# A change to a kernel

A Trainium2 kernel in raw Bass. Each change is traced through the code before it is run; then its result is given, and at the end why.

## The inputs

From the reference program:

~~~python
D_MODEL = 2048
BATCH = 1
SEQ = 256
DEPTH = 1
GRID_W = 64
CTX_LEN = 256
EPS = 1e-6
MLA_HEADS = 8
MLA_NOPE = 128
MLA_ROPE = 64
MLA_V = 128
MLA_Q_RANK = 512
MLA_KV_RANK = 512
MLA_SCALE = (MLA_NOPE + MLA_ROPE) ** -0.5
ROPE_BASE = 10000.0
NA_HEADS = 4
NA_HEAD_DIM = 128
NA_KH = 8
NA_KW = 16
NA_SCALE = NA_HEAD_DIM ** -0.5
FN_GROUPS = 4
FN_CH = 128
MLA_WIDTH = MLA_HEADS * MLA_V
NA_WIDTH = NA_HEADS * NA_HEAD_DIM
FN_WIDTH = FN_GROUPS * FN_CH
MIX_WIDTH = MLA_WIDTH + NA_WIDTH + FN_WIDTH
IN_SPLITS = (MLA_Q_RANK, MLA_KV_RANK, MLA_ROPE, NA_WIDTH, NA_WIDTH, NA_WIDTH, FN_WIDTH)
IN_COLS = sum(IN_SPLITS)
D_FF = 5632
CONV_W = 3
Q_BLOCK = 128
HEAD_DIM = 64
A_Q_HEADS = 16
A_KV_HEADS = 4
A_GROUP = A_Q_HEADS // A_KV_HEADS
WINDOW = 128
B_HEADS = 16
BLOCK = 128
D_FF_2 = ((8 * D_MODEL // 3 + 255) // 256) * 256
A_Q_W = A_Q_HEADS * HEAD_DIM
A_KV_W = A_KV_HEADS * HEAD_DIM
B_W = B_HEADS * HEAD_DIM
IN_WIDTH = sum(IN_SPLITS_2)
_drawn_inputs = setup_inputs
def setup_inputs(seed=0):
    out = dict(first_inputs(seed))
    for name, value in second_inputs(seed + 1).items():
        if name != "x":
            out[name + "_2"] = value
    return out
def setup_inputs(seed=0):
    import zlib
    import numpy as np
    out = dict(_drawn_inputs(seed))
    spreads = {}
    factors = {'g_attn': 7.577,
     'g_ffn': 3.292,
     'g_q': 8.0,
     'g_kv': 8.0,
     'na_rpb': 8.0,
     'conv_b': 4.058,
     'norm_mix_g_2': 5.144,
     'sink_logits_2': 17.777,
     'norm_ffn_g_2': 4.065,
     'norm_final_g_2': 7.653}
    for name, (base, spread) in spreads.items():
        noise = np.random.default_rng([zlib.crc32(name.encode()), seed]).standard_normal(out[name].shape)
        drawn = base * np.exp(spread * noise) if base else spread * noise
        out[name] = __import__('jax').numpy.asarray(drawn.astype(out[name].dtype))
    for name, factor in factors.items():
        out[name] = (out[name] * factor).astype(out[name].dtype)
    return out
~~~

## The kernel

This version passes the check below. Parts that the changes do not touch are left out, as marked.

~~~python
from contextlib import ExitStack
import numpy as np
import concourse.bass as bass
from concourse import mybir
F32 = mybir.dt.float32
F32R = mybir.dt.float32r
ALU = mybir.AluOpType
ACT = mybir.ActivationFunctionType
AX_X = mybir.AxisListType.X
P = 128
D = 2048
T = 256
KT = D // P
FF = 5632
FT = FF // P
# ... lines 16 to 19 left out
DEEP = 4
CH = 1024
GW = 512
# ... lines 23 to 30 left out
MLA_H, NOPE, ROPE, VD, RANK = 8, 128, 64, 128, 512
RT = RANK // P
MLA_SCALE = (NOPE + ROPE) ** -0.5
NA_H, NA_ROWS, GRID_W, NA_KH, NA_KW = 4, 4, 64, 8, 16
NA_SCALE = 128 ** -0.5
FN_G = 4
HEADS = MLA_H + NA_H
# ... lines 38 to 44 left out
for _name, _n in (("b_first", 4 * KT), ("b_late", 4 * KT), ("g_attn", KT), ("g_ffn", KT),
                  ("g_q", RT), ("g_kv", RT), ("conv_w", 3 * 2 * FT), ("conv_b", 2 * FT),
# ... lines 47 to 55 left out
for _s, _n in (("kn", CPG), ("vn", CPG), ("uqn", 4), ("uqr", 2), ("ukn", 4), ("ukv", 4), ("f", CPG), ("qn", CPG),
               ("out", 4 * CPG), ("up", 22 * CPG), ("down", 2 * FT),
               ("qa", 2 * CPG), ("kva", CPG), ("qkb", 4 * CPG), ("vb", 2 * CPG), ("gates", 4 * KT),
               ("bra", 16), ("brb", 16), ("out2", 4 * CPG), ("up2", 22 * CPG), ("down2", 2 * FT)):
# ... lines 60 to 65 left out
for _s, _per in (("kn", 2), ("vn", 2), ("ukn", 2), ("ukv", 2), ("qn", 2), ("f", 2)):
    for _i in range(2 if _s == "kn" else 0, sum(q[0] == _s for q in CHUNKS)):
        EXTRA[AT[(_s, _i)]] = _per + (_s == "vn" and 1 <= _i <= 4)
# ... lines 69 to 86 left out
    for _ in range(EXTRA.get(_c, 0)):
# ... lines 88 to 90 left out
PLACE = [_p % (RR + DEEP) if _p < N_DEEP else (_p - N_DEEP) % RR for _p in range(len(SEQ))]
# ... lines 92 to 105 left out
OM_HI_STEP = {12: 0, 14: 2, 15: 1, 18: 3}
OM_LO_STEP = {12: 0, 14: 2, 18: 3}
OM_ORDER = {0: 1, 2: 2, 1: 3, 3: 4}
SUMS = {}
N_SUMS = 0
for _s, _n in (("out", 12), ("up", 88), ("down", 16), ("qa", 8), ("kva", 2), ("qkb", 16),
               ("gates", 2 * KT), ("bra", 16), ("out2", 16), ("up2", 88), ("down2", 16)):
    SUMS[_s] = N_SUMS
    N_SUMS += _n
BY_TOKEN = 3
GATE_SLOTS = [(2, 1, 1, 1, 1)] * 5 + [(2, 2, 1, 1, 1)] * 4 + [(2, 0, 0, 0, 4)]
GATE_AT = [[sum(map(sum, GATE_SLOTS[:i])) + sum(GATE_SLOTS[i][:k]) for k in range(6)] for i in range(PAIRS + 2)]
assert GATE_AT[-1][-1] == 4 * KT
ROWS = {}
N_ROWS = 0
for _s, _n in (("kva", 2), ("vb", 4)):
    ROWS[_s] = N_ROWS
    N_ROWS += _n
NORM = {}
# ... lines 125 to 128 left out
def host_tables():
# ... lines 130 to 135 left out
    for half, where in enumerate((pos // GRID_W, pos % GRID_W)):
        for i in range(n):
            a, b = half * 2 * n + i, half * 2 * n + n + i
# ... lines 139 to 169 left out
def two_blocks(nc, stream, cvec_d, c_bc_d, vecs_d, xc_d, x_d, rpb, w_fnet, base_tab, rope_tab, dft_tab, na_mask,
               stick_tab, dist_tab, g_bc_d, out_d):
    ctx = ExitStack()
    with ctx:
        def sem(name):
            return ctx.enter_context(nc.semaphore(name))
        top = [-(-nc.sbuf_base // 32) * 32]
        def place(name, shape, dt=F32, at=None):
            size = 4 * int(np.prod(shape[1:]))
            if at is None:
                at = top[0]
                top[0] += -(-size // 32) * 32
            assert at + size <= nc.sbuf_usable_end, (name, at + size - nc.sbuf_usable_end)
            return nc.alloc_sbuf_tensor_at(name, shape, dt, offset=at), at
        K1 = 1024
        raw, _ = place("raw", [P, RR, CH])
        first_mod, _ = place("first_mod", [P, KT, 4])
        first_gain, _ = place("first_gain", [P, KT, 2])
        hi, _ = place("hi", [P, R, CH], F32R)
        lo, _ = place("lo", [P, R, CH], F32R)
        x, home = place("x", [P, KT, T])
        tmp, tmp_at = place("tmp", [P, 4, T])
        base, _ = place("base", [P, 2 * P + 3])
        ident, ones, pick, eps0 = base[:, 0:P], base[:, P:2 * P], base[:, 2 * P:2 * P + 2], base[:, 2 * P + 2:2 * P + 3]
        vecs, _ = place("vecs", [P, NV])
        cvec, _ = place("cvec", [P, 2, KT])
        csil, csil_at = place("csil", [P, KT, QUAD])
        mrows, _ = place("mrows", [P, 2, 2 * P])
        late_part, _ = place("late_part", [P, 4 * KT, 2])
        late, _ = place("late", [P, 4 * KT])
        ffn_gain, _ = place("ffn_gain", [P, KT])
        mix_gain, _ = place("mix_gain", [P, KT])
        mask, _ = place("mask", [P, GRID_W])
        std, std_at = place("std", [P, T])
        rinv, _ = place("rinv", [P, 2, T])
        small, _ = place("small", [P, 8 * 24])
        rope, rope_at = place("rope", [P, 2 * T + P])
        cos, sin, rot = rope[:, 0:T], rope[:, T:2 * T], rope[:, 2 * T:2 * T + P]
        top[0] += (32 - top[0]) % 128
# ... lines 209 to 248 stand in the diff
        va, _ = place("va", [P, 2, A_KV * HD], at=reg + 10 * K1)
        qkb, _ = place("qkb", [P, 2 * PAIRS, T], at=reg + 12 * K1)
        vb, _ = place("vb", [P, 2, B_H * HD], at=reg + 28 * K1)
        gates, _ = place("gates", [P, 2 * KT, T], at=reg + 36 * K1)
        W3 = 3 * P
        sa, _ = place("sa", [P, 2, 2, W3], at=reg + 68 * K1)
        saT, _ = place("saT", [P, 2, 2, W3], at=reg + 74 * K1)
        sp_, _ = place("sp_", [P, 2, 2, W3], at=reg + 80 * K1)
        sp_lo, _ = place("sp_lo", [P, 2, 2, W3], F32R, reg + 80 * K1)
        sp_hi, _ = place("sp_hi", [P, 2, W3], F32R, csil_at)
        tri_ones, _ = place("tri_ones", [P, 2 * P], F32R, csil_at + 3 * K1)
        zb, _ = place("zb", [P, 3, 2, W3], at=reg + 86 * K1)
        lnb, _ = place("lnb", [P, 2, W3], at=tmp_at)
# ... lines 262 to 271 stand in the diff
        def vec(name, i=0, n=1):
            o = VEC[name][0] + i
            return vecs[:, o:o + n]
        def half(bank, i):
            return ps[:, bank, i * T:(i + 1) * T]
        def by_two(v):
            return v.rearrange("p (s t) -> p s t", s=2)
        def o2_of(kt):
            return oq[:, kt] if kt < 4 else pair[:, kt]
        def o2_pair(t, part):
            return oq[:, 2 * t:2 * t + 2, part, :] if t < 2 else pair[:, 2 * t:2 * t + 2, part, :]
        def knope(h):
            return holes[:, KT + 2 * h:KT + 2 * h + 2, 1, :]
        def v_of(k, h):
            return holes[:, 4 * k + h // 2, 1, (h % 2) * VD:(h % 2 + 1) * VD]
        landed = [sem(f"landed{i}") for i in range(RR + DEEP)]
        s_c_base, s_vecs, s_cbc_rope = sem("c_base_landed"), sem("vecs_landed"), sem("cbc_rope_landed")
        s_xc = [sem(f"xc_landed{i}") for i in range(4)]
        s_dft, s_bias, s_tables2 = sem("dft_landed"), sem("bias_landed"), sem("tables2_landed")
        x_again, stored = sem("x_again"), sem("stored")
        hi_ready, lo_ready, weights_used, extra_used = sem("hi_ready"), sem("lo_ready"), sem("weights_used"), sem("extra_used")
        silu_c, c_ready, mod_used = sem("silu_c"), sem("c_ready"), sem("mod_used")
        sqx_pool = sem("sqx_pool")
        sqx_piece, sqx_added, sqx_sum, stdx, rinvx = sem("sqx_piece"), sem("sqx_added"), sem("sqx_sum"), sem("stdx"), sem("rinvx")
        mod_rows, mod_turned, mod_ready, gain_ready = sem("mod_rows"), sem("mod_turned"), sem("mod_ready"), sem("gain_ready")
# ... lines 297 to 305 left out
        uq_copied, uk_copied, v_copied = sem("uq_copied"), sem("uk_copied"), sem("v_copied")
# ... lines 307 to 340 left out
        def sqx_slot(kt):
# ... lines 342 to 344 left out
            return sqx_cbc[:, i - 6] if i < 10 else (sq_acc[:, 1], sq_slot[:, 0], sq_slot[:, 1])[i - 10]
        def raw_of(p):
            return raw[:, PLACE[p], :] if PLACE[p] < RR else raw_deep[:, PLACE[p] - RR, :]
        def split_view(part, c, k, n):
            return part[:, c % R, 0:k * n].rearrange("p (k n) -> p k n", k=k)
        def split_hi(e, a, b):
            for c in range(a, min(b, N_CHUNKS)):
# ... lines 352 to 355 left out
                if CHUNKS[c][0] == "kr":
                    src = raw_of(p)[:, 0:CH // 2].rearrange("p (k n) -> p k n", n=ROPE)
                    dst = hi[:, c % R, :].rearrange("p (k j n) -> p k j n", j=2, n=ROPE)
                    e.activation(dst[:, :, 0], src, ACT.Copy)
                    e.activation(dst[:, :, 1], src, ACT.Copy).then_inc(hi_ready, 1)
                else:
                    e.activation(hi[:, c % R, :], raw_of(p), ACT.Copy).then_inc(hi_ready, 1)
        def split_lo(e, a, b):
            for c in range(a, min(b, N_CHUNKS)):
                p = POS[("weights", c)]
                e.wait_ge(hi_ready, c + 1)
                if CHUNKS[c][0] == "kr":
                    src = raw_of(p)[:, 0:CH // 2].rearrange("p (k n) -> p k n", n=ROPE)
# ... lines 369 to 377 left out
        def late_dot(e, i):
# ... lines 379 to 382 left out
            e.tensor_tensor_reduce(out=raw_of(p), in0=raw_of(p), in1=c_bc[:, (i % 2) * CH:(i % 2 + 1) * CH], scale=1.0,
# ... lines 384 to 424 left out
        def by_column(e, c, banks, act, kt0):
            e.wait_ge(lo_ready, c + 2)
            for m in range(4):
                for k in range(4):
                    ch = c + k // 2
                    r = features(e, banks[m], split_view(hi, ch, 2, GW)[:, k % 2, tok(m)],
                                 split_view(lo, ch, 2, GW)[:, k % 2, tok(m)], act(kt0 + k), False, k == 3)
# ... lines 432 to 434 left out
        def columns(tile, tt, q, n=1):
            return tile[:, tt, q * GW:(q + n) * GW]
# ... lines 437 to 439 left out
        def _(e):
            e.dma_start(cvec[:], cvec_d).then_inc(s_c_base, 16)
            e.dma_start(base[:], base_tab).then_inc(s_c_base, 16)
            def load(p):
# ... lines 444 to 451 left out
                if SEQ[p][0] == "weights" and CHUNKS[SEQ[p][1]][0] == "kr":
                    e.dma_start(raw_of(p)[:, 0:CH // 2], stream[p, :, 0:CH // 2]).then_inc(landed[PLACE[p]], 16)
                else:
                    e.dma_start(raw_of(p), stream[p]).then_inc(landed[PLACE[p]], 16)
            for i in range(4):
                e.dma_start(xc[:, 4 * i:4 * i + 4], xc_d[:, 4 * i:4 * i + 4]).then_inc(s_xc[i], 16)
# ... lines 458 to 463 left out
            e.dma_start(c_bc[:], c_bc_d).then_inc(s_cbc_rope, 16)
# ... lines 465 to 467 left out
            def store(tt, q, n):
                e.dma_start(out_d[tt * P:(tt + 1) * P, q * GW:(q + n) * GW], columns(out_sb, tt, q, n)).then_inc(stored, 16)
# ... lines 470 to 480 left out
        def square(e, n, src, scale=None):
            if n >= 2:
                e.wait_ge(sq_added, n - 1)
            if scale is None:
                e.activation(sq_slot[:, n % 2], src, ACT.Square).then_inc(sq_piece, 1)
            else:
                e.activation(sq_slot[:, n % 2, 0], src[:, 0], ACT.Square, scale=scale[:, 0:1])
                e.activation(sq_slot[:, n % 2, 1], src[:, 1], ACT.Square, scale=scale[:, 1:2]).then_inc(sq_piece, 1)
        def add_square(e, n, acc, first, apart=1):
            e.wait_ge(sq_piece, n + 1)
            if first:
                e.tensor_copy(acc, sq_slot[:, n % 2]).then_inc(sq_added, 1)
            else:
                e.wait_ge(sq_added, n + 1 - apart)
                e.tensor_tensor(acc, acc, sq_slot[:, n % 2], ALU.add).then_inc(sq_added, 1)
# ... lines 496 to 500 left out
        def root(e, name):
# ... lines 502 to 505 left out
            e.activation(std[:], ps[:, STAT[name], 0:T], ACT.Sqrt, bias=vec("eps"), scale=1.0 / (n * P))\
                .then_inc(std_ready, 1)
        def inv_rms(e, name, slot=0):
            idx = NORM[name][2]
            e.wait_ge(std_ready, idx + 1)
            e.reciprocal(rinv[:, slot, :], std[:]).then_inc(rinv_ready, 1)
            e.wait_ge(rinv_ready, idx + 1)
        def norm_scale(e, name, t, src, g, slot=0, out=None):
            if out is None:
                out = tmp[:, t % 4, :]
            e.scalar_tensor_tensor(out=out, in0=src, scalar=g, in1=rinv[:, slot, :], op0=ALU.mult, op1=ALU.mult)\
# ... lines 517 to 528 left out
        def norm_hi_part(e, name, shift=None):
            for t in range(KT):
# ... lines 531 to 534 left out
                e.activation(pair[:, t, 0, :], tmp[:, t % 4, :], ACT.Copy if shift is None else ACT.Identity, bias=b)\
# ... lines 536 to 559 left out
        def gained_hi(e, name, t):
            e.activation(pair[:, t, 0, :], x[:, t, :], ACT.Copy, scale=GAIN[name](t)).then_inc(norm_hi, 1)
# ... lines 562 to 571 left out
        def _(e):
            e.memset(csil[:], 0.0).then_inc(zeroed, 1)
            for j, kt in enumerate(POOL_SQ):
                e.wait_ge(s_xc[kt // 4], 16)
                e.tensor_tensor(tmp[:, 2 * (j > 0):2 * (j > 0) + 2, :], xc[:, kt], xc[:, kt], ALU.mult).then_inc(sqx_pool, 1)
# ... lines 577 to 581 left out
            for kt in range(KT):
                if kt >= 2:
                    e.wait_ge(xc_lo, kt - 1)
                e.tensor_tensor(tmp[:, 2 * (kt % 2):2 * (kt % 2) + 2, :], xc[:, kt], rinv[:], ALU.mult)\
                    .then_inc(xc_scaled, 1)
            e.wait_ge(c_sq, 2)
            e.tensor_tensor(sq_acc[:, 0], sq_slot[:, 0], sq_slot[:, 1], ALU.add).then_inc(c_added, 1)
            for m in range(1, RT):
                e.wait_ge(c_sq, 2 + m + 1)
                e.wait_ge(c_added, m)
                e.tensor_tensor(sq_acc[:, 1], sq_acc[:, 1], sq_slot[:, (m - 1) % 2], ALU.add).then_inc(c_added, 1)
        @block.scalar
        def _(e):
# ... lines 595 to 598 left out
            def rows(kt):
# ... lines 600 to 602 left out
                e.activation(mrows[:, kt % 2, :], ps[:, 6, 0:2 * P], ACT.Copy).then_inc(mod_rows, 1)
            def first_hi(kt):
# ... lines 605 to 607 left out
                for v in range(2):
                    e.activation(t[:, v, :], t[:, v, :], ACT.Identity, bias=first_mod[:, kt, 2 + v:3 + v],
                                 scale=first_gain[:, kt, v:v + 1]).then_inc(xc_mod, 1)
                e.wait_ge(xc_mod, 2 * kt + 2)
                e.activation(both[:, kt, 0], t, ACT.Copy).then_inc(xc_hi, 1)
            for kt in ACT_SQ:
                e.wait_ge(s_xc[kt // 4], 16)
                e.activation(sqx_slot(kt), xc[:, kt], ACT.Square).then_inc(sqx_piece, 1)
            e.wait_ge(sqx_sum, 1)
            e.activation(rinv[:].rearrange("p s t -> p (s t)"), ps[:, 5, :], ACT.Sqrt, bias=eps0, scale=1.0 / D)\
# ... lines 618 to 625 left out
            to = BASE["kn"] + 2
# ... lines 627 to 629 left out
            for b in range(2):
                e.activation(sq_slot[:, b], by_two(ps[:, b, :]), ACT.Square).then_inc(c_sq, 1)
                for i in range(2):
                    e.activation(cqn[:, 2 * b + i, 0, :], half(b, i), ACT.Copy, scale=vec("g_q", 2 * b + i))\
                        .then_inc(cq_hi, 1)
            for m in range(RT):
# ... lines 636 to 639 left out
                dst = sq_acc[:, 1] if m == 0 else sq_slot[:, (m - 1) % 2]
                e.activation(dst, by_two(ps[:, 2 + m, :]), ACT.Square).then_inc(c_sq, 1)
                e.activation(ckvn[:, m, 0, :], ps[:, 2 + m, :], ACT.Copy, scale=vec("g_kv", m)).then_inc(ckv_hi, 1)
# ... lines 643 to 648 left out
            e.activation(tmp[:, 0, :], half(6, 0), ACT.Copy).then_inc(kr_copied, 1)
            e.activation(tmp[:, 3, :], half(6, 1), ACT.Copy).then_inc(kr_copied, 1)
            e.wait_ge(s_cbc_rope, 32)
            e.activation(c_bc[:], c_bc[:], ACT.Silu).then_inc(c_ready, 1)
            e.preload_act_table_set("sqrt_and_others")
            at = upto(at, "kn", CPG - 1)
            e.wait_ge(weights_used, BASE["kn"] + CPG)
            for m in range(4):
                e.activation(kn[:, m], by_two(ps[:, (7, 0, 1, 2)[m], :]), ACT.Copy).then_inc(kn_copied, 1)
            at = upto(at, "vn", 5)
            e.wait_ge(c_stat, 1)
            e.activation(std[:], half(7, 0), ACT.Sqrt, bias=vec("eps"), scale=1.0 / RANK).then_inc(c_std, 1)
            e.wait_ge(c_stat, 2)
            e.activation(rinv[:].rearrange("p s t -> p (s t)"), ps[:, 0, :], ACT.Sqrt, bias=vec("eps"),
                         scale=1.0 / RANK).then_inc(c_std, 1)
            e.wait_ge(c_stat, 3)
            e.activation(small[:, 160:164], ps[:, 1, 0:4], ACT.Sqrt, bias=vec("eps"), scale=1.0 / RANK)\
                .then_inc(c_std, 1)
            e.wait_ge(kr_roped, 1)
            e.activation(khigh[:], tmp[:, 2:4, :], ACT.Copy).then_inc(rope_hi, 1)
            at = upto(at, "vn", CPG - 1)
            e.wait_ge(weights_used, BASE["vn"] + CPG)
            for tt in range(4):
                e.activation(vn[:, tt, :], ps[:, 3 + tt, :], ACT.Copy).then_inc(vn_copied, 1)
            for r in range(NA_ROWS):
                a0 = NA_KH - 1 - r
                src = rpb[:, :, a0:a0 + NA_ROWS, :].rearrange("w h a c -> w h (a c)")
                e.dma_start(bias[(r % 2) * GRID_W:(r % 2 + 1) * GRID_W, :, r // 2, :], src).then_inc(s_bias, 16)
# ... lines 677 to 679 left out
            e.activation(qeven[0:ROPE], qrope[0:ROPE], ACT.Copy).then_inc(rope_hi, 1)
            e.activation(qodd[ROPE:P], qrope[ROPE:P], ACT.Copy).then_inc(rope_hi, 1)
            at = upto(at, "ukv", 2)
            e.wait_ge(q_roped, 4)
            e.dma_start(qeven[ROPE:P].bitcast(F32), qrope_lo[0:ROPE].bitcast(F32)).then_inc(qr_moved, 16)
            e.dma_start(qodd[0:ROPE].bitcast(F32), qrope_lo[ROPE:P].bitcast(F32)).then_inc(qr_moved, 16)
            for gg in range(2):
                e.wait_ge(weights_used, BASE["ukv"] + 2 * (gg + 1))
                e.wait_ge(c_rinv, 3)
                for tt in range(4):
                    bk = ((1, 2, 3, 4), (5, 6, 7, 0))[gg][tt]
                    e.activation(holes[:, 4 * tt + 2 * gg:4 * tt + 2 * gg + 2, 1, :], by_two(ps[:, bk, :]), ACT.Copy,
                                 scale=small[:, 160 + tt:161 + tt]).then_inc(v_copied, 1)
                if gg == 0:
                    at = upto(at, "ukv", 4)
            e.wait_ge(uq_copied, 6)
            e.dma_start(dft_c[:], dft_tab[:, 4 * T:4 * T + 2 * P]).then_inc(s_dft, 16)
            e.wait_ge(q_roped, 2)
            e.dma_start(dft[:], dft_tab[:, 0:4 * T]).then_inc(s_dft, 16)
            e.dma_start(wfn[:], w_fnet.rearrange("g c d -> c g d")).then_inc(s_dft, 16)
            N = 2 * HEADS
            for n in range(N + 2):
                h, t = n // 2, n % 2
                if n == 2 * CPG:
                    e.wait_ge(weights_used, BASE["qn"] + CPG)
                    e.activation(qn[:, 0:2, :], by_two(ps[:, 1, :]), ACT.Copy).then_inc(qn_copied, 1)
                    e.activation(qn[:, 2:4, :], by_two(ps[:, 2, :]), ACT.Copy).then_inc(qn_copied, 1)
                if n < N:
# ... lines 708 to 710 left out
                    src = ps[:, 3 + n % 3, :] if h < MLA_H else prob[:, h % 2, t, :]
                    e.activation(prob[:, h % 2, t, :], src, ACT.Exp, bias=small[:, 24 + n:25 + n],
                                 scale=MLA_SCALE if h < MLA_H else 1.0,
                                 accum_out=small[:, 48 + n:49 + n]).then_inc(exps, 1)
                if n in OM_HI_STEP:
                    c = OM_HI_STEP[n]
                    e.wait_ge(weights_used, BASE["qn"] + 4)
                    e.wait_ge(o_raw, 2 * c + 2)
                    e.activation(pair[:, 2 * c:2 * c + 2, 0, :], qnope[:, 2 * c:2 * c + 2, :], ACT.Copy).then_inc(om_hi, 1)
                if n == 17:
                    e.wait_ge(fn_copied, 2)
                    for c in (0, 2):
                        e.activation(pair[:, HEADS + c:HEADS + c + 2, 0, :], of_raw[:, c:c + 2, :], ACT.Copy).then_inc(of_hi, 1)
                if n < CPG:
                    at = upto(at, "f", n + 1)
                elif n < 2 * CPG:
                    at = upto(at, "qn", n - CPG + 1)
                elif n in OUT_STEP:
                    at = upto(at, "out", OUT_STEP[n] + 1)
                if n in (9, 10, 11, 12):
                    e.wait_ge(uv_done, n - 8)
                    e.activation(uv[:, n - 9, :], ps[:, 7, :], ACT.Copy).then_inc(uv_copied, 1)
                if n in (15, 16):
                    e.wait_ge(fn_done, n - 14)
                    e.activation(of_raw[:, 2 * (n - 15):2 * (n - 15) + 2, :], by_two(ps[:, 7, :]), ACT.Copy)\
# ... lines 736 to 739 left out
                if 1 <= n <= N:
# ... lines 741 to 745 left out
                    e.activation(probT[:, hh % 2, :, (i % 2) * P:(i % 2 + 1) * P],
                                 ps[:, 6, :].rearrange("p (k q) -> p k q", k=4), ACT.Copy).then_inc(flips_copied, 1)
                if n >= 3 and n % 2:
                    hh = (n - 3) // 2
                    e.wait_ge(mixed, hh + 1)
                    if hh < MLA_H:
                        e.activation(qnope[:, hh, :], half(0, hh % 2), ACT.Copy).then_inc(o_raw, 1)
                    else:
                        e.activation(pair[:, hh, 0, :], half(0, hh % 2), ACT.Copy).then_inc(on_hi, 1)
                if n == CPG - 1:
                    e.wait_ge(weights_used, BASE["f"] + CPG)
                    for tt in range(2):
                        e.activation(f_sb[:, tt, :], ps[:, 1 + tt, :], ACT.Copy).then_inc(f_copied, 1)
            def out_squares(g):
                for i in range(2):
# ... lines 761 to 764 left out
                    else:
                        e.wait_ge(sq_added, SQ["ffn"] + 6)
                        for a in range(2):
                            e.wait_ge(resid, RES["out"] + t + a + 1)
                            e.activation(sq_slot[:, 1, a], x[:, t + a, :], ACT.Square).then_inc(last_square, 1)
# ... lines 770 to 829 left out
            def ffn(s_up, s_down, n_ffn, conv, hid, gate, val):
                def turn(j):
                    b = BASE[s_up] + TURN * j
                    u = SUMS[s_up] + 8 * j
                    def centre_tap(group_, buf, m):
                        f = FT * group_ + m + 4 * j
                        e.activation(buf[:, m, :], tmp[:, m, :], ACT.Identity, bias=vec("conv_b", f),
                                     scale=vec("conv_w", 2 * FT + f)).then_inc(centre, 1)
                    def hidden(m):
                        e.wait_ge(prod, 44 * n_ffn + m + 1 + 4 * j)
                        e.activation(hid[:, 4 * j + m, 0, :], val[:, m, :], ACT.Copy).then_inc(hid_hi, 1)
                    for m in range(4):
                        c = b + LEAD + CPG + 2 * m
                        split_hi(e, c, c + 2)
                        if conv:
                            e.wait_ge(sums_ready, u + m + 1)
                            centre_tap(0, gate, m)
                        else:
                            e.wait_ge(gate_scaled, 4 * j + m + 1)
                            e.activation(gate[:, m, :], tmp[:, m, :], ACT.Silu).then_inc(silu_done, 1)
                    for m in range(4):
                        c = b + LEAD + 2 * CPG + 2 * m
                        split_hi(e, c, c + 2)
                        if conv:
                            e.wait_ge(sides, 2 * m + 2 + 16 * j)
                            e.activation(gate[:, m, :], gate[:, m, :], ACT.Silu).then_inc(silu_done, 1)
                            e.wait_ge(sums_ready, u + 4 + m + 1)
                            centre_tap(1, val, m)
# ... lines 858 to 863 left out
            ffn("up", "down", 0, True, hid, gate, val)
            e.wait_ge(late_gain, 2)
            onto_x_gained(BASE["down"] + LEAD + CPG, "down", FT // 2, down_tiles)
# ... lines 867 to 869 left out
            e.activation(std[:], rinv[:, 1, :], ACT.Sqrt, bias=vec("eps")).then_inc(std_ready, 1)
# ... lines 871 to 877 left out
            for tt in range(2):
                e.activation(va[:, tt, :], ps[:, 2 + tt, 0:A_KV * HD], ACT.Copy, scale=small[:, 170 + tt:171 + tt])\
# ... lines 880 to 882 left out
            for g in range(2):
# ... lines 884 to 886 left out
                for tt in range(2):
                    e.activation(vb[:, tt, g * GW:(g + 1) * GW], ps[:, 4 + 2 * g + tt, :], ACT.Copy,
                                 scale=small[:, 170 + tt:171 + tt]).then_inc(rows_copied, 1)
            e.wait_ge(s_tables2, 32)
            e.activation(tri_ones[:, 0:P], stick[:, W3:W3 + P], ACT.Copy).then_inc(rows_copied, 1)
            e.activation(tri_ones[:, P:2 * P], ones, ACT.Copy).then_inc(rows_copied, 1)
            e.preload_act_table_set("natural_log_exp_and_others")
            def o2_split(t):
                e.wait_ge(o2_raw, 2 * (t % 4) + 2)
                e.activation(o2_pair(t, 0), qkb[:, 2 * t:2 * t + 2, :], ACT.Copy).then_inc(o2_hi, 1)
            for i in range(PAIRS + 2):
# ... lines 898 to 900 left out
                if i < PAIRS:
                    e.wait_ge(sw_neg, 2 * (i + 1))
                    e.activation(small[:, 128:132], small[:, 132:136], ACT.Exp).then_inc(sw_exps, 1)
                    for h in range(2):
                        for b_ in range(2):
                            q = slice(0, P) if b_ == 0 else slice(P, W3)
                            k = 2 * h + b_
                            e.activation(sa[:, i % 2, h, q], sa[:, i % 2, h, q], ACT.Exp,
                                         bias=small[:, 136 + k:137 + k],
                                         accum_out=small[:, 140 + k:141 + k]).then_inc(sw_exps, 1)
                hi_of(1)
                if i < PAIRS:
# ... lines 913 to 917 left out
                    e.activation(lnb[:], lnb[:], ACT.Exp, scale=-1.0).then_inc(sb_step, 1)
                    e.wait_ge(sb_step, 3 * i + 2)
                    e.activation(lnb[:], lnb[:], ACT.Ln, bias=1.0).then_inc(sb_ln, 1)
                if 1 <= i <= PAIRS:
# ... lines 922 to 925 left out
                    e.activation(saT[:, n % 2], ps[:, 4:6, 0:W3], ACT.Copy).then_inc(sw_flipc, 1)
                hi_of(2)
                hi_of(3)
                if i < PAIRS:
# ... lines 930 to 932 left out
                    e.activation(sp_hi[:], sp_[:, i % 2], ACT.Copy).then_inc(sb_step, 1)
# ... lines 934 to 958 left out
            for g in range(4):
# ... lines 960 to 962 left out
                for m in range(2):
                    t = 4 * g + 2 * m
                    e.wait_ge(merged, t + 2)
                    e.activation(pair2[:, t:t + 2, 0, :], gates[:, t:t + 2, :], ACT.Copy).then_inc(m_hi, 2)
# ... lines 967 to 970 left out
            def copy_turned(n):
                q, tt, bank = turned_at(n)
                e.wait_ge(tok_turned, n + 1)
                e.activation(columns(x_tok, tt, q), bank, ACT.Copy).then_inc(tok_act, 1)
            def square_tokens(q, tt):
# ... lines 976 to 978 left out
                e.activation(tmp[:, 2 * tt:2 * tt + 2, :].rearrange("p a t -> p (a t)"), columns(x_tok, tt, q), ACT.Square,
                             accum_out=small[:, 8 + 2 * q + tt:9 + 2 * q + tt]).then_inc(tok_act, 1)
# ... lines 981 to 985 left out
            e.wait_ge(hid_lo, 2 * FT)
            e.dma_start(g_bc[:], g_bc_d).then_inc(s_tables2, 16)
# ... lines 988 to 1000 left out
            for tt in range(2):
                square_tokens(3, tt)
                e.wait_ge(tok_act, 15 + 2 * tt)
                e.activation(small[:, 26 + tt:27 + tt], small[:, 14 + tt:15 + tt], ACT.Sqrt, bias=small[:, 24 + tt:25 + tt],
                             scale=1.0 / D).then_inc(tok_act, 1)
# ... lines 1006 to 1009 left out
        def _(e):
# ... lines 1011 to 1028 left out
            e.reciprocal(rinv[:], rinv[:]).then_inc(rinvx, 1)
# ... lines 1030 to 1038 left out
            for m in range(RT):
                e.wait_ge(cq_hi, m + 1 if m % 2 else m + 2)
                e.scalar_tensor_tensor(out=cqn[:, m, 1, :], in0=half(m // 2, m % 2), scalar=vec("g_q", m),
                                       in1=cqn[:, m, 0, :].bitcast(F32), op0=ALU.mult, op1=ALU.subtract).then_inc(cq_lo, 1)
            for m in range(RT):
                e.wait_ge(ckv_hi, m + 1)
                e.scalar_tensor_tensor(out=ckvn[:, m, 1, :], in0=ps[:, 2 + m, :], scalar=vec("g_kv", m),
                                       in1=ckvn[:, m, 0, :].bitcast(F32), op0=ALU.mult, op1=ALU.subtract).then_inc(ckv_lo, 1)
# ... lines 1047 to 1055 left out
            e.tensor_tensor(tmp[:, 2, :], half(2, 0), sin, ALU.mult).then_inc(kr_mul, 1)
# ... lines 1057 to 1061 left out
            e.reciprocal(rinv[:], rinv[:]).then_inc(c_rinv, 1)
            at = upto(at, "vn", 7)
            e.reciprocal(small[:, 160:164], small[:, 160:164]).then_inc(c_rinv, 1)
# ... lines 1065 to 1080 left out
            for g in range(4):
                e.wait_ge(weights_used, BASE["ukn"] + g + 1)
                for m in range(2):
                    h = 2 * g + m
                    bk = (7, 0, 1, 2, 7, 0, 5, 6)[h]
                    e.tensor_tensor(knope(h), by_two(ps[:, bk, :]), rinv[:], ALU.mult).then_inc(uk_copied, 1)
# ... lines 1087 to 1098 left out
            e.tensor_tensor(qrope_lo[0:ROPE], qrope[0:ROPE], qeven[0:ROPE].bitcast(F32), ALU.subtract).then_inc(q_roped, 1)
# ... lines 1100 to 1102 left out
            def om_low(c):
                e.wait_ge(om_hi, OM_ORDER[c])
                e.wait_ge(mixed, MLA_H if c % 2 else MLA_H // 2)
                e.tensor_tensor(pair[:, 2 * c:2 * c + 2, 1, :], qnope[:, 2 * c:2 * c + 2, :],
                                pair[:, 2 * c:2 * c + 2, 0, :].bitcast(F32), ALU.subtract).then_inc(om_lo, 1)
            for n in range(N + 2):
# ... lines 1109 to 1111 left out
                if n < N:
                    e.wait_ge(scores, n + 1)
                    bk = ps[:, 3 + n % 3, :]
                    if h >= MLA_H:
                        if n == 2 * MLA_H:
                            e.wait_ge(bias_masked, NA_H)
# ... lines 1118 to 1122 left out
                        e.tensor_scalar(pb[:, T:2 * T], bk[:, T:2 * T], NA_SCALE, None, ALU.mult).then_inc(biased, 1)
                        e.wait_ge(biased, 2 * (n - 2 * MLA_H + 1))
                        e.tensor_reduce(small[:, n:n + 1], pb, AX_X, ALU.max).then_inc(maxed, 1)
                    else:
                        e.tensor_reduce(small[:, n:n + 1], bk, AX_X, ALU.max).then_inc(maxed, 1)
                    e.wait_ge(maxed, n + 1)
                    e.tensor_scalar(small[:, 24 + n:25 + n], small[:, n:n + 1],
                                    -(MLA_SCALE if h < MLA_H else 1.0), None, ALU.mult).then_inc(negmax, 1)
# ... lines 1131 to 1142 left out
                if n < N:
                    e.wait_ge(exps, n + 1)
                    e.reciprocal(small[:, 72 + n:73 + n], small[:, 48 + n:49 + n]).then_inc(recips, 1)
                    e.wait_ge(recips, n + 1)
                    pb = prob[:, h % 2, t, :]
                    e.tensor_scalar(pb, pb, small[:, 72 + n:73 + n], None, ALU.mult).then_inc(probs, 1)
                if n in (13, 14):
                    e.wait_ge(spec_done, n - 12)
                    e.tensor_copy(spec[:, 2 * (n - 13):2 * (n - 13) + 2, :], by_two(ps[:, 7, :])).then_inc(spec_copied, 1)
# ... lines 1152 to 1158 left out
                if n >= 2 * MLA_H + 3 and n % 2:
                    hh = (n - 3) // 2
                    e.wait_ge(on_hi, hh - MLA_H + 1)
# ... lines 1162 to 1179 left out
            def by_rinv(n, m):
                e.wait_ge(sums_ready, SUMS["down2"] + n + 1)
                e.tensor_tensor(tmp[:, m, :], tmp[:, m, :], rinv[:, 0, :], ALU.mult).then_inc(scaled, 1)
# ... lines 1183 to 1265 left out
            def ffn(s_up, s_down, n_ffn, conv, hid, gate, val):
                def turn(j):
# ... lines 1268 to 1292 left out
                    def gate_by_rinv(m):
                        e.wait_ge(sums_ready, u + m + 1)
                        e.tensor_tensor(tmp[:, m, :], tmp[:, m, :], rinv[:, 0, :], ALU.mult).then_inc(gate_scaled, 1)
# ... lines 1296 to 1342 left out
            e.tensor_tensor(rinv[:, 1, :], rinv[:, 0, :], rinv[:, 0, :], ALU.mult).then_inc(mix_ms, 1)
# ... lines 1344 to 1352 left out
            e.tensor_tensor(rinv[:, 1, :], rinv[:, 1, :], rinv[:, 0, :], ALU.mult).then_inc(mix_ms, 1)
# ... lines 1354 to 1359 left out
            for g in range(2):
                if g:
# ... lines 1362 to 1364 left out
                    e.tensor_copy(small[:, 170:172], ps[:, 3, 0:2]).then_inc(r_copied, 1)
# ... lines 1366 to 1399 left out
            def gate_sums(g):
# ... lines 1401 to 1405 left out
                e.tensor_tensor(v, v, rinv[:, 1, :].unsqueeze(1).to_broadcast([P, 2, T]), ALU.mult).then_inc(gates_raw, 1)
            for i in range(PAIRS + 2):
# ... lines 1408 to 1412 left out
                if i < PAIRS:
# ... lines 1414 to 1431 left out
                    e.tensor_tensor(small[:, 144:148], small[:, 144:148], sk, ALU.max).then_inc(sw_max, 1)
                    e.wait_ge(sw_max, 3 * i + 3)
                    e.tensor_tensor(small[:, 132:136], sk, small[:, 144:148], ALU.subtract).then_inc(sw_neg, 1)
                    e.tensor_scalar(small[:, 136:140], small[:, 144:148], -1.0, None, ALU.mult).then_inc(sw_neg, 1)
# ... lines 1436 to 1443 left out
                if i < PAIRS:
                    e.wait_ge(sw_exps, 5 * (i + 1))
                    e.tensor_tensor(small[:, 148:152], small[:, 140:144], small[:, 128:132], ALU.add).then_inc(sw_sum, 1)
                    e.wait_ge(sw_sum, 2 * i + 1)
                    e.reciprocal(small[:, 152:156], small[:, 148:152]).then_inc(sw_sum, 1)
# ... lines 1449 to 1489 left out
            for g in range(4):
# ... lines 1491 to 1494 left out
                for m in range(2):
                    v = gates[:, KT + 4 * g + 2 * m:KT + 4 * g + 2 * m + 2, :]
                    e.tensor_tensor(v, v, by_two(ps[:, 4 + 2 * (g % 2) + m, :]), ALU.mult).then_inc(gated, 2)
# ... lines 1498 to 1525 left out
            e.tensor_copy(small[:, 0:2], ps[:, 3, 0:2]).then_inc(r_copied, 1)
# ... lines 1527 to 1543 left out
            e.tensor_tensor(small[:, 20:22], small[:, 8:10], small[:, 10:12], ALU.add).then_inc(tok_rinv, 1)
            e.wait_ge(tok_rinv, 1)
            e.tensor_tensor(small[:, 22:24], small[:, 20:22], small[:, 12:14], ALU.add).then_inc(tok_rinv, 1)
            e.wait_ge(tok_rinv, 2)
            e.tensor_scalar(small[:, 24:26], small[:, 22:24], 1.0 / D, vec("eps"), ALU.mult, ALU.add).then_inc(tok_rinv, 1)
            split_lo(e, N_CHUNKS - 8, N_CHUNKS)
            for tt in range(2):
# ... lines 1551 to 1556 left out
                e.reciprocal(small[:, 28 + tt:29 + tt], small[:, 26 + tt:27 + tt]).then_inc(tok_rinv, 1)
# ... lines 1558 to 1560 left out
                e.scalar_tensor_tensor(out=columns(out_sb, tt, 3), in0=columns(x_tok, tt, 3), scalar=r,
                                       in1=g_bc[:, 3 * GW:4 * GW], op0=ALU.mult, op1=ALU.mult).then_inc(out_dve, 1)
                e.tensor_scalar(columns(out_sb, tt, 2), columns(out_sb, tt, 2), r, None, ALU.mult).then_inc(out_dve, 1)
        @block.tensor
        def _(e):
# ... lines 1566 to 1625 left out
            add_squares(sq_acc[:, 0], False, True).then_inc(sqx_sum, 1)
# ... lines 1627 to 1663 left out
            def statistics(kt):
                if kt == 8:
                    e.wait_ge(kn_copied, 4)
                    e.wait_ge(c_added, RT)
# ... lines 1668 to 1676 left out
                    e.matmul(half(2, 0), rot, tmp[:, 0, :], start=True, stop=True).then_inc(kr_turned, 1)
# ... lines 1678 to 1680 left out
            for g in range(4):
                def uqn_jobs(kt, whi, wlo, first_, last, g=g):
                    if kt == 0:
                        if g == 0:
                            e.wait_ge(c_std, 3)
                            e.wait_ge(cq_lo, RT)
# ... lines 1687 to 1701 left out
            for g in range(4):
                def ukn_jobs(kt, whi, wlo, first_, last, g=g):
                    for m in range(2):
# ... lines 1705 to 1713 left out
                        bk = (7, 0, 1, 2, 7, 0, 5, 6)[2 * g + m]
# ... lines 1715 to 1718 left out
                if g == 0:
                    e.wait_ge(uq_copied, 6)
                    for t in range(4):
                        e.matmul(half(3 + t // 2, t % 2), rot, qrope[:, t, :], start=True, stop=True).then_inc(q_turned, 1)
            for gg in range(2):
                def ukv_jobs(kt, whi, wlo, first_, last, gg=gg):
                    for tt in range(4):
# ... lines 1726 to 1734 left out
                        bk = ((1, 2, 3, 4), (5, 6, 7, 0))[gg][tt]
# ... lines 1736 to 2230 left out
def lay_out(inputs):
# ... lines 2232 to 2255 left out
    out = dict(
        stream=lay_stream(g), cvec=np.stack([cols(g["c"]), cols(g["c_ctx"])], axis=1),
        c_bc=np.broadcast_to(g["c"].reshape(1, D), (P, D)), vecs=vecs,
        g_bc=np.broadcast_to(g["norm_final_g_2"].reshape(1, D), (P, D)),
        xc=np.stack([tiles(g["x"]), tiles(g["ctx"])], axis=2), x=tiles(g["x"]), rpb=toeplitz(g["na_rpb"][0]),
# ... lines 2261 to 2277 left out
~~~

## The check

Each version is built for the chip and then run in the instruction-level simulator with its race detector on. The run must end, and the outputs must be finite and agree with the reference within bounds. A version can fail by a data race, a semaphore race, a deadlock, NaN or inf, wrong values, a read of memory that it has not written, or a refusal by the build. The simulator fills memory that was never written with NaN and refuses most reads of bytes that still belong to an earlier tile.

## Change 1, to the kernel above

~~~diff
--- before.py
+++ after.py
@@ -209,40 +209,42 @@
         pair, both_at = place("pair", [P, KT, 2, T], F32R)
         reg = top[0]
         assert reg + 96 * K1 + 96 <= nc.sbuf_usable_end, reg + 96 * K1 - nc.sbuf_usable_end
-        both, _ = place("both", [P, KT, 2, 2, T], F32R, both_at)
-        holes, _ = place("holes", [P, 2 * KT, 2, T], F32, both_at)
-        xc, _ = place("xc", [P, KT, 2, T], at=reg + 32 * K1)
-        kn, _ = place("kn", [P, NA_H, 2, T], at=reg + 32 * K1)
-        vn, _ = place("vn", [P, 4, GW], at=reg + 40 * K1)
-        cqn, _ = place("cqn", [P, RT, 2, T], F32R, reg + 48 * K1)
-        qn, _ = place("qn", [P, NA_H, T], at=reg + 48 * K1)
-        f_sb, _ = place("f_sb", [P, 2, GW], at=reg + 52 * K1)
-        bias, _ = place("bias", [P, NA_H, 2, T], at=reg + 56 * K1)
-        raw_deep, _ = place("raw_deep", [P, DEEP, CH], at=reg + 64 * K1)
-        ckvn, _ = place("ckvn", [P, RT, 2, 2 * T], F32R, reg + 64 * K1)
-        prob, _ = place("prob", [P, 2, 2, 2 * T], at=reg + 64 * K1)
-        probT, _ = place("probT", [P, 2, 4, T], at=reg + 72 * K1)
-        c_bc, _ = place("c_bc", [P, D], at=reg + 80 * K1)
+        SHIFT = 96
+        reg1 = reg + SHIFT
+        both, _ = place("both", [P, KT, 2, 2, T], F32R, both_at + SHIFT)
+        holes, _ = place("holes", [P, 2 * KT, 2, T], F32, both_at + SHIFT)
+        xc, _ = place("xc", [P, KT, 2, T], at=reg1 + 32 * K1)
+        kn, _ = place("kn", [P, NA_H, 2, T], at=reg1 + 32 * K1)
+        vn, _ = place("vn", [P, 4, GW], at=reg1 + 40 * K1)
+        cqn, _ = place("cqn", [P, RT, 2, T], F32R, reg1 + 48 * K1)
+        qn, _ = place("qn", [P, NA_H, T], at=reg1 + 48 * K1)
+        f_sb, _ = place("f_sb", [P, 2, GW], at=reg1 + 52 * K1)
+        bias, _ = place("bias", [P, NA_H, 2, T], at=reg1 + 56 * K1)
+        raw_deep, _ = place("raw_deep", [P, DEEP, CH], at=reg1 + 64 * K1)
+        ckvn, _ = place("ckvn", [P, RT, 2, 2 * T], F32R, reg1 + 64 * K1)
+        prob, _ = place("prob", [P, 2, 2, 2 * T], at=reg1 + 64 * K1)
+        probT, _ = place("probT", [P, 2, 4, T], at=reg1 + 72 * K1)
+        c_bc, _ = place("c_bc", [P, D], at=reg1 + 80 * K1)
         qnope, _ = place("qnope", [P, MLA_H, T], at=home)
         qrope, _ = place("qrope", [P, MLA_H // 2, T], at=home + 8 * K1)
         qrope_lo, _ = place("qrope_lo", [P, MLA_H // 2, T], F32R, home + 8 * K1)
-        qeven, _ = place("qeven", [P, MLA_H // 2, T], F32R, reg + 48 * K1)
+        qeven, _ = place("qeven", [P, MLA_H // 2, T], F32R, reg1 + 48 * K1)
         qodd, _ = place("qodd", [P, MLA_H // 2, T], F32R, csil_at)
         klow, _ = place("klow", [P, 2, T], F32R, home + 12 * K1)
         khigh, _ = place("khigh", [P, 2, T], F32R, home + 14 * K1)
         dft, _ = place("dft", [P, 4 * T], at=tmp_at)
         dft_c, _ = place("dft_c", [P, 2 * P], at=std_at)
         wfn, _ = place("wfn", [P, FN_G, P], at=rope_at)
-        uv, _ = place("uv", [P, FN_G, 2 * T], at=reg + 88 * K1)
-        spec, _ = place("spec", [P, FN_G, T], at=reg + 52 * K1)
-        of_raw, _ = place("of_raw", [P, FN_G, T], at=reg + 88 * K1)
+        uv, _ = place("uv", [P, FN_G, 2 * T], at=reg1 + 88 * K1)
+        spec, _ = place("spec", [P, FN_G, T], at=reg1 + 52 * K1)
+        of_raw, _ = place("of_raw", [P, FN_G, T], at=reg1 + 88 * K1)
         hid, _ = place("hid", [P, FT, 2, T], F32R, reg)
-        sq_acc, _ = place("sq_acc", [P, 2, 2, T], at=reg + 88 * K1)
-        sq_slot, _ = place("sq_slot", [P, 2, 2, T], at=reg + 92 * K1)
+        sq_acc, _ = place("sq_acc", [P, 2, 2, T], at=reg1 + 88 * K1)
+        sq_slot, _ = place("sq_slot", [P, 2, 2, T], at=reg1 + 92 * K1)
         sqx_home, _ = place("sqx_home", [P, 6, 2, T], at=home)
-        sqx_cbc, _ = place("sqx_cbc", [P, 4, 2, T], at=reg + 80 * K1)
-        gate, _ = place("gate", [P, 4, T], at=reg + 88 * K1)
-        val, _ = place("val", [P, 4, T], at=reg + 92 * K1)
+        sqx_cbc, _ = place("sqx_cbc", [P, 4, 2, T], at=reg1 + 80 * K1)
+        gate, _ = place("gate", [P, 4, T], at=reg1 + 88 * K1)
+        val, _ = place("val", [P, 4, T], at=reg1 + 92 * K1)
         qa, _ = place("qa", [P, PAIRS, T], at=reg)
         oq, _ = place("oq", [P, 4, 2, T], F32R, reg)
         ka, _ = place("ka", [P, 2, T], at=reg + 8 * K1)
@@ -262,10 +264,10 @@
         dist, _ = place("dist", [P, 2 * P], at=reg + 95 * K1)
         stick, _ = place("stick", [P, 4 * P], at=rope_at)
         x_tok, _ = place("x_tok", [P, 2, D], at=both_at)
-        hid2, _ = place("hid2", [P, FT, 2, T], F32R, reg + 96)
-        gate2, _ = place("gate2", [P, 4, T], at=reg + 88 * K1 + 96)
-        val2, _ = place("val2", [P, 4, T], at=reg + 92 * K1 + 96)
-        g_bc, _ = place("g_bc", [P, D], at=reg + 88 * K1 + 96)
+        hid2, _ = place("hid2", [P, FT, 2, T], F32R, reg + SHIFT)
+        gate2, _ = place("gate2", [P, 4, T], at=reg + 88 * K1 + SHIFT)
+        val2, _ = place("val2", [P, 4, T], at=reg + 92 * K1 + SHIFT)
+        g_bc, _ = place("g_bc", [P, D], at=reg + 88 * K1 + SHIFT)
         out_sb, _ = place("out_sb", [P, 2, D], at=both_at + 16 * K1)
         pair2, _ = place("pair2", [P, KT, 2, T], F32R, reg)
         ps = ctx.enter_context(nc.psum_tensor("ps", [P, 8, 512], F32))
~~~

### Trace

1. The hunks in order.
   - Hunk 1 adds `SHIFT = 96` and `reg1 = reg + SHIFT`.
   - It moves `both` and `holes` from `both_at` to `both_at + 96`.
   - It moves `xc`, `kn`, `vn`, `cqn`, `qn`, `f_sb`, `bias`, `raw_deep`, `ckvn`, `prob`, `probT`, `c_bc`, `qeven`, `uv`, `spec`, `of_raw`, `sq_acc`, `sq_slot`, `sqx_cbc`, `gate` and `val` from `reg + k` to `reg1 + k`.
   - `pair` (at `both_at`), `hid`, `qa`, `oq` and `ka` (at `reg`) stay, as do the aliases on `home`, `csil_at`, `tmp_at`, `std_at` and `rope_at`.
   - Hunk 2 writes `SHIFT` for the literal 96 in `hid2`, `gate2`, `val2` and `g_bc`. The addresses are the same.
   - No semaphore, PSUM bank, shape or index changes.

2. Space. The furthest moved tiles include `uv`, 4·512·4 = 8192 bytes at `reg1 + 88K`, and `val`, 4096 bytes at `reg1 + 92K`. Both end at `reg + 96K + 96`. The standing assert is `reg + 96 * K1 + 96 <= nc.sbuf_usable_end`, so the build accepts them to the byte. 96 is a multiple of 32 and of 4, so fp32 element alignment holds.

3. Does `both` now run into `xc`? `both` has 16·2·2·256·4 = 64K bytes. It starts at `both_at + 96`, where `reg = both_at + 32K`, and ends at `reg + 32K + 96`, which is `xc`'s new start. Closed by `xc ... at=reg1 + 32 * K1`.

4. Moved tiles against each other. `kn` 32–40K, `vn` 40–48K, `cqn` 48–56K, `bias` 56–64K, `raw_deep` 64–80K, `c_bc` 80–88K and `sq_acc`/`sq_slot` 88–96K all carry the same 96. Their mutual overlaps are the old ones.

5. Moved tiles against `hid`. `hid` has 44·2·1K = 88K and ends at `reg + 88K`. `gate` and `sq_acc` start 96 bytes above that, so these stay apart. The last 96 bytes of `c_bc` now pass `reg + 88K`, where `uv` at `reg1 + 88K` begins exactly after it.

6. `val` against the second block. `val` m=2 now covers `[reg+94K+96, reg+95K+96)` and touches the first 96 bytes of `dist` at `reg + 95K`. Before, only m=3 touched `dist`. The `dist` load and its wait are in left-out lines, so nothing is concluded here.

7. `pair` against `holes`, a pair of views that no longer share a base. Offsets below are from `both_at`.
   - `pair[:, t, 0]` covers `[2K·t, 2K·t + 1K)`.
   - `pair[:, t, 1]` covers `[2K·t + 1K, 2K·t + 2K)`.
   - `holes[:, j, 1]` covered `[2K·j + 1K, 2K·j + 2K)`, exactly the part 1 slot of `pair`. It now covers `[2K·j + 1K + 96, 2K·j + 2K + 96)`.
   
   So the last 96 bytes, 24 fp32 columns, of `holes[:, j, 1]` lie under `pair[:, j + 1, 0, 0:24]`. Those columns hold V: `v_of(k, h)` is `holes[:, 4 * k + h // 2, 1, (h % 2) * VD:...]`. The tail is columns 104 to 127 of the odd head h = 2(j mod 4) + 1, key tile k = j // 4.

8. Are any of those tails live when `pair[:, t, 0]` is written? The waits of the passing code for V were made for part 1 only: `om_low` waits for `mixed`, `MLA_H if c % 2 else MLA_H // 2`. The high part had no V beneath it. The scalar engine's trips follow.
   - n=12, c=0 writes t=0,1. The tail of j=0 is k=0, h=1. The engine passed `e.wait_ge(mixed, 2)` at n=5. Harmless.
   - n=14, c=2 writes t=4,5. t=4 lies over the tail of j=3, which is k=0, h=7. The waits are `e.wait_ge(o_raw, 6)` and `weights_used`. Head 7 cannot be mixed yet, because its second half is exponentiated at n=15. t=5 lies over j=4, k=1, h=1, which is finished.
   - n=15, c=1 writes t=2,3, over the tails of h=3 and h=5. The wait for `mixed` 6 at n=13 covers both.
   - n=18, c=3 writes t=6,7, over j=5 (h=3) and j=6 (h=5). Both are finished.

9. Following n=14. V of head 7, key tile 0, columns 104 to 127 is replaced by the copy of `qnope[:, 4]`. Head 7's mixing needs `probT` from the `flips_copied` copies at n=15 and n=16, later on the same scalar queue. The Trainium skill's PSUM page states that ScalarE is a strict FIFO, and those increments fire on completion. The damage is therefore ordered before the read: finite wrong values on every schedule, confined to 24 columns of one head.

10. The other high part writes: `if n == 17:` waits `fn_copied` 2 and then writes `pair[:, HEADS + c:HEADS + c + 2, 0, :]` for c = 0, 2, that is t = 12 to 15.
    - t=12 lies over the tail of j=11: k=2, h=7.
    - t=13, 14 and 15 lie over j=12, 13 and 14: h = 1, 3 and 5, finished.
    
    Has the tensor engine finished reading `v_of(2, 7)`? The scalar engine's `e.wait_ge(mixed, hh + 1)` with hh=7 stands at n=17 but below the `of_hi` writes. Before them it has waited only for `mixed` 7 at n=15. Both `fn_copied` increments belong to its own work at n=15 and n=16.

11. Could another wait order it? Head 7's mixing can start once the flips of i=15 are copied at n=16, just before. The exp of n=17 depends on vector maxima, which wait `scores` ≥ 18. That would cover the mixing only if the tensor queue placed mixing 7 ahead of scores 17. The tensor loop is left out. The drain `hh = (n - 3) // 2` and the loop length `N + 2` fit a queue with scores n, flips n−1, then mixing of n−2, which puts mixing 7 after scores 17. On that order nothing printed separates the tensor engine's read of `v_of(2, 7)` from the scalar write of `pair[:, 12, 0, 0:24]`. It is a write after read with no edge.

12. `on_hi` writes t = 8 to 11 from n=19, after `mixed` ≥ 9. The tails of j=7 to 10 are finished, so this closes. `knope` uses j ≥ 16, above `pair` entirely. The part 1 writes of `om_low` meet only j = t among the V slots, as before.

13. Weighing. The 96 bytes tear the interlock between `pair` and `holes`. The overwrite of head 7's V at n=14 is certain and gives wrong numbers, but it would show only when outputs are compared. The unordered write at n=17 over `v_of(2, 7)` would be reported by the race detector during the run, before any comparison. It rests on the unseen tensor order, for which the printed loop shape speaks. A data race is expected first, with wrong values as the alternative.

Verdict before the run: it fails with a data race (chance of passing: 4 in 100).

### Result

The version read memory that it had not written, or went out of bounds.

~~~text
RuntimeError: Attempt to read data for sbuf tensor holes_72 (id: 29) accessed memory that's potentially conflicting with
  - pair_70 (line 183, 
~~~

## Trying a fix

Steps 7 to 9 found this. The message's `holes_72` and `pair_70`, on a line cut after "line 183", are those tiles: the 96-byte tail of V under `pair[:, t, 0]`. The moved `holes` line is the fault; restoring its base `both_at` restores the interleave with `pair`, which `hid` prevents moving up.

~~~diff
--- before.py
+++ after.py
@@ -213,5 +213,5 @@
         reg1 = reg + SHIFT
         both, _ = place("both", [P, KT, 2, 2, T], F32R, both_at + SHIFT)
-        holes, _ = place("holes", [P, 2 * KT, 2, T], F32, both_at + SHIFT)
+        holes, _ = place("holes", [P, 2 * KT, 2, T], F32, both_at)
         xc, _ = place("xc", [P, KT, 2, T], at=reg1 + 32 * K1)
         kn, _ = place("kn", [P, NA_H, 2, T], at=reg1 + 32 * K1)
~~~

Each V slot again matches one part 1 slot of `pair`, which the waits on `mixed` cover. `holes` ends at `reg + 32K`, below `kn`, and no total grows. `both` stays moved; its reads should finish before the `ukn` and `ukv` copies write `holes`. The main risk is hidden: `val` and `sq_slot` now touch 96 more bytes of `dist`, whose load is left out. A pass is likely. Chance of passing: 84 in 100.

The patched version read memory that it had not written, or went out of bounds.

~~~text
RuntimeError: Attempt to read data for sbuf tensor both_71 (id: 28) accessed memory that's potentially conflicting with
  - holes_72 (line 183, 
~~~

### A second try, on top of the first

The first patch was incomplete: the clash with `pair_70` is gone, and the cut message names a read of `both_71` against `holes_72`, again at line 183. `both[:, kt, part, v]` is the 1 KiB slot `2 * kt + part` of `holes`, row v. `holes` fills row 1 only, leaving row 0, the x half, alone. Its V copies wait for `ukv`, while `f` and `qn` chunks are consumed later, at n below `2 * CPG`; their matmuls, left out, likely read row 0 of `both`. With `both` still 96 bytes up, the last 96 bytes of its row 0 lie under the first 96 of `holes[:, j, 1]`, overwritten by V or key copies. The moved `both` line set this off. One base for all three views restores the interlock; `pair` cannot move without running into `hid`, so `both` returns to `both_at`.

~~~diff
--- before.py
+++ after.py
@@ -212,5 +212,5 @@
         SHIFT = 96
         reg1 = reg + SHIFT
-        both, _ = place("both", [P, KT, 2, 2, T], F32R, both_at + SHIFT)
+        both, _ = place("both", [P, KT, 2, 2, T], F32R, both_at)
         holes, _ = place("holes", [P, 2 * KT, 2, T], F32, both_at)
         xc, _ = place("xc", [P, KT, 2, T], at=reg1 + 32 * K1)
~~~

With `both`, `holes` and `pair` on `both_at`, their overlaps are those of the passing kernel. `both` ends at `reg + 32K`, 96 bytes below `xc`, and the other tiles of the change keep their common shift. No count or total changes. What remains is the second block: `val` and `sq_slot` reach 96 bytes further into `dist`, and the load of `dist` is left out. That is a small risk against a likely pass. Chance of passing: 86 in 100.

The patched version passed the check.

The run confirms that `both` and `holes` on `both_at` pass; the patched version was not run on a chip. Together the patches cure both faults, giving up the shift of these two tiles.

- "1 KiB slot": slots are 2 KiB, rows 1 KiB.
- "reads should finish before": a guess at left-out lines, refuted.
- "likely read row 0 of `both`": the message names only `both_71`. The reading lines are left out, so that they are the `f` and `qn` matmuls stays inferred.
- "96 bytes further into `dist`": all was covered before; rows `val[:, 2]` and `sq_slot[:, 1, 0]` newly touch it.

## Why change 1 failed

The check refuses a read through `holes` of bytes that a later write through `pair` has taken; this rule comes from the check's description. Head 7's V, `v_of(0, 7)`, is the likely slice, and the tail of j=11 the other candidate. Before the change a common base kept high-part writes off V. By the code a chip would be harmed too (not run): head 7 would multiply by `qnope` values in 24 columns.

The first patch opened a second fault between two tiles that the change had moved together. A tile with live rows and one written into its dead rows must keep an offset at which the writes miss the rows still to be read. Otherwise a read of a live row meets bytes that the other tile has taken.

The trace in hindsight. Step 13 went wrong in saying that the n=14 overwrite "would show only when outputs are compared", and step 9 had already gone wrong in the same way with "finite wrong values on every schedule". Both assumed that a foreign write under a live tile stays silent, though the check as printed refuses most reads of bytes that belong to another tile. That read, in head 7's mixing, is certain on every schedule. Step 13 still ranked above it the write at n=17, whose race rests in step 11 on a tensor order that is not printed.

The geometry of step 7 and the trips of steps 8 and 10 hold. The possible race over `v_of(2, 7)` is absent from the patched version, since no tail of `holes` lies under a high part of `pair` any more. No run shows whether the race detector would have reported it.

To carry over. When one of several aliased SBUF tiles is shifted, by a change or by its repair, recompute for each pair of views which slices overlap and which are still live at each write. Where a write through one name is surely followed by a read, through the other, of bytes that still belong to the first, forecast the ownership refusal, which meets most such reads, before wrong values or a merely possible race.
